# A change to a kernel

A Trainium2 kernel in Tile. Each change is traced through the code before it is run; then its result is given, and at the end why.

## The inputs

From the reference program:

~~~python
D_MODEL = 2048
BATCH = 1
SEQ = 256
DEPTH = 1
N_META = 16
CONV_CH = D_MODEL
CONV_WIDTH = 31
GLA_HEADS = 4
GLA_DK = D_MODEL // 2 // GLA_HEADS
GLA_DV = D_MODEL // GLA_HEADS
GLA_GATE_RANK = 16
GLA_TAU = 16.0
GLA_CHUNK = 64
PEER_HEADS = 8
PEER_NKEYS = 128
PEER_N = PEER_NKEYS * PEER_NKEYS
PEER_DK = 256
PEER_TOPK = 16
PEER_TOKEN_BLOCK = 128
EPS = 1e-6
COL_CONV = 2 * CONV_CH
COL_Q = GLA_HEADS * GLA_DK
COL_K = GLA_HEADS * GLA_DK
COL_V = GLA_HEADS * GLA_DV
COL_R = GLA_HEADS * GLA_DV
COL_A = GLA_GATE_RANK
COL_MERGE = 2 * D_MODEL
COL_TOTAL = COL_CONV + COL_Q + COL_K + COL_V + COL_R + COL_A + COL_MERGE
N_MEM = 256
N_MIXERS = 2
EXPAND = 2
INNER = EXPAND * D_MODEL
XA_HEADS = 4
XA_WIDTH = INNER // 4
XA_DIM = XA_WIDTH // XA_HEADS
MIX_WIDTH = INNER - XA_WIDTH
DN_HEAD_DIM = 128
DN_V_HEADS = MIX_WIDTH // DN_HEAD_DIM
DN_QK_HEADS = DN_V_HEADS // 2
DN_QK_WIDTH = DN_QK_HEADS * DN_HEAD_DIM
DN_CONV = 4
DN_CHUNK = 64
SB_HEAD_DIM = 128
SB_BLOCK = 128
def setup_inputs(seed=0):
    out = dict(first_inputs(seed))
    for name, value in second_inputs(seed + 1).items():
        if name != "x":
            out[name + "_2"] = value
    return out
def setup_inputs(seed=0):
    import zlib
    import numpy as np
    out = dict(_drawn_inputs(seed))
    spreads = {}
    factors = {'conv_ln_g': 2.966,
     'conv_ln_b': 3.087,
     'gla_norm_g': 3.449,
     'norm_g_2': 3.802,
     'mem_norm_g_2': 8.0,
     'xa_q_norm_g_2': 8.0,
     'xa_k_norm_g_2': 8.0,
     'dn_out_norm_g_2': 6.136}
    for name, (base, spread) in spreads.items():
        noise = np.random.default_rng([zlib.crc32(name.encode()), seed]).standard_normal(out[name].shape)
        drawn = base * np.exp(spread * noise) if base else spread * noise
        out[name] = __import__('jax').numpy.asarray(drawn.astype(out[name].dtype))
    for name, factor in factors.items():
        out[name] = (out[name] * factor).astype(out[name].dtype)
    return out
~~~

## The kernel

This version passes the check below. Parts that the changes do not touch are left out, as marked.

~~~python
import math
from contextlib import ExitStack
import concourse.bass as bass
import concourse.tile as tile
from concourse import mybir
F32 = mybir.dt.float32
F32R = mybir.dt.float32r
I32 = mybir.dt.int32
U32 = mybir.dt.uint32
BF = mybir.dt.bfloat16
AF = mybir.ActivationFunctionType
OP = mybir.AluOpType
AX = mybir.AxisListType
PSUM = bass.MemoryType.PSUM
D = 2048
KT = D // 128
NT = 256
NM = 16
# ... lines 19 to 25 left out
class Background:
    def __init__(self):
        self.work = []
        self.busy = False
        self.fine = False
    def add(self, gen, rate):
        self.work.append([gen, rate, 0.0])
        return self.work[-1]
    def tick(self, fine=False):
        if self.busy or fine != self.fine:
            return
        self.busy = True
        for w in list(self.work):
            w[2] += w[1] / 16.0 if fine else w[1]
            while w[2] >= 1.0:
                w[2] -= 1.0
                if next(w[0], StopIteration) is StopIteration:
                    self.work.remove(w)
                    break
        self.busy = False
    def drain(self, item=None):
        self.busy = True
        for w in list(self.work):
            if item is None or w is item:
                for _ in w[0]:
# ... lines 51 to 63 stand in the diff
    hp = ctx.enter_context(pool("hp"))
    st = ctx.enter_context(pool("stream", bufs=2))
    sm = ctx.enter_context(pool("small", bufs=4))
    pxp = ctx.enter_context(ExitStack())
    xp = pxp.enter_context(pool("xp"))
    ps = ctx.enter_context(pool("ps", bufs=2, space=PSUM))
    def acc():
        return ps.tile([128, 512], F32, name="acc", tag="acc", bufs=4)
    def ptp():
# ... lines 73 to 83 stand in the diff
    nc.sync.dma_start(meta, I["meta_tokens"])
    h = hp.tile([128, 2, D], F32, name="h")
    for t in range(2):
        nc.sync.dma_start(h[:, t], I["x"][0, t * 128:(t + 1) * 128, :])
    ident = cst.tile([128, 128], F32, name="ident")
    triu = cst.tile([128, 128], F32, name="triu")
    mneg = cst.tile([128, 128], F32, name="mneg")
    tok = cst.tile([128, 2], F32, name="tok")
    iota_b = cst.tile([128, 16], BF, name="iota_b")
    ones = cst.tile([128, 128], F32, name="ones")
    lev0 = cst.tile([128, 128], F32, name="lev0")
    plv = ctx.enter_context(ExitStack())
# ... lines 96 to 99 left out
    with pool("setup") as su:
        jp = su.tile([128, 128], I32, name="jp")
        G.iota(jp, pattern=[[1, 128]], base=0, channel_multiplier=-1)
        col = su.tile([128, 128], I32, name="col")
        G.iota(col, pattern=[[1, 128]], base=0, channel_multiplier=0)
        row = su.tile([128, 128], I32, name="row")
        G.iota(row, pattern=[[0, 128]], base=0, channel_multiplier=1)
        V.tensor_scalar(ident, jp, 0.0, None, op0=OP.is_equal)
        V.tensor_scalar(triu, jp, 0.0, None, op0=OP.is_ge)
        upper = su.tile([128, 128], F32, name="upper")
        V.tensor_scalar(upper, jp, 0.0, None, op0=OP.is_gt)
        V.tensor_scalar(mneg, triu, 1.0, BIG, op0=OP.subtract, op1=OP.mult)
# ... lines 112 to 116 left out
        V.tensor_tensor(row, row, col, op=OP.bitwise_xor)
# ... lines 118 to 126 left out
        rows = su.tile([5, 128], F32, name="xrows")
# ... lines 128 to 134 left out
        T.transpose(p[:, :5], rows, ident[:5, :5])
        V.tensor_copy(xag, p[:, :5])
        V.tensor_scalar(xag[:, 0:2], xag[:, 0:2], 1.0 / 16.0, None, op0=OP.mult)
# ... lines 138 to 140 left out
    def split_store(hi, lo, src, scale=None):
        if scale is None:
            S.copy(hi, src)
            V.tensor_sub(lo, src, hi)
        else:
            S.activation(hi, src, AF.Copy, scale=scale)
# ... lines 147 to 160 stand in the diff
        lo = st.tile([128] + shape, F32R, name="lo", tag="lo", bufs=HL)
        return hi, lo
    def stream(src, nk, n, tick=True):
        raw = load(src, [nk, n])
        if tick:
            bg.tick()
        for f in range(2):
            hi, lo = split_tiles([nk // 2, n])
            split_store(hi, lo, raw[:, f * (nk // 2):(f + 1) * (nk // 2)])
            yield f * (nk // 2), hi, lo
    def mm3(o, lh, ll, rh, rl, start, stop):
        T.matmul(o, lhsT=lh, rhs=rh, start=start, stop=False)
        T.matmul(o, lhsT=lh, rhs=rl, start=False, stop=False)
        T.matmul(o, lhsT=ll, rhs=rh, start=False, stop=stop)
        if o.shape[-1] > 256:
            bg.tick(True)
        bg.tick(True)
# ... lines 178 to 185 stand in the diff
                    for kk in range(4):
                        k = kg * 8 + k0 + kk
# ... lines 188 to 197 stand in the diff
                    for kk in range(2):
                        k = kg * 4 + k0 + kk
                        mm3(a[t], xh[:, k, ts], xl[:, k, ts], hi[:, kk], lo[:, kk], k == 0, k == nk - 1)
        return a
    def rsqrt(v, shape, wk=None):
        r = (wk or sm).tile(shape, F32, name="rs_r")
        u = (wk or sm).tile(shape, F32, name="rs_u")
        V.tensor_scalar(u.bitcast(I32), v.bitcast(I32), 1, None, op0=OP.logical_shift_right)
        V.tensor_scalar(r.bitcast(I32), u.bitcast(I32), -1.0, float(0x5F3759DF), op0=OP.mult, op1=OP.add)
        V.tensor_scalar(v, v, -0.5, None, op0=OP.mult)
        for _ in range(3):
            V.tensor_mul(u, r, r)
            V.tensor_mul(u, u, v)
            V.scalar_tensor_tensor(r, u, 1.5, r, op0=OP.add, op1=OP.mult)
        return r
    def rstd_of(ss, n, shape, wk=None):
        v = (wk or sm).tile(shape, F32, name="rs_v")
        V.tensor_scalar(v, ss, 1.0 / n, EPS, op0=OP.mult, op1=OP.add)
        return rsqrt(v, shape, wk)
    def square_sums(srcs, junk):
        ss = sm.tile([128, len(srcs)], F32, name="ssn")
        if any(n < 128 for _, n, _ in srcs):
            V.memset(ss, 1.0)
        for i, (x, n, _) in enumerate(srcs):
            S.activation(junk[:n], x, AF.Square, accum_out=ss[:n, i:i + 1])
# ... lines 223 to 230 stand in the diff
            for t, x in enumerate(srcs):
                S.activation(bv[:, q % 2, t], x[:, q * 512:(q + 1) * 512], AF.Copy, scale=rs[:, t:t + 1])
        scale(0)
        yield
        for k in range(KT):
            if k % 4 == 0 and k < 12:
                scale(k // 4 + 1)
            p = (ptp, pmm)[k % 2]()
            for t in range(2):
                T.transpose(p[:, t * 128:(t + 1) * 128], chunk(bv[:, k // 4 % 2, t], k % 4), ident)
            split_store(xh[:, k], xl[:, k], p[:, :NT], gcol(k))
# ... lines 242 to 246 left out
        for i, (_, n, o) in enumerate(toks):
# ... lines 248 to 253 left out
        a = xp.tile([128, KT, n], F32R, name="xh", tag="xh")
        b = xp.tile([128, KT, n], F32R, name="xl", tag="xl")
        return a, b
    w_in = I["w_in"][0]
    xh, xl = x_tiles(NM + NT)
    toks = [(meta, NM, 0), (h[:, 0], 128, NM), (h[:, 1], 128, NM + 128)]
    rB = along(nw1, rstd_of(square_sums(toks, nw1.tile([128, D], F32, name="junk")), D, [128, 3]), toks)
# ... lines 261 to 268 left out
    table = tc.dram_tile([128 * 128 * NT, 1], F32, name="table")
    zq = iter(range(16))
    def zeros(x):
        z = cst.tile([128, 128], F32, name="zero", tag="zero", bufs=1)
        V.tensor_scalar(z.bitcast(I32), x.bitcast(I32), 0, None, op0=OP.bitwise_and)
        nc.gpsimd.dma_start(table.rearrange("(q p a b) o -> q p a (b o)", q=16, p=128, b=128)[next(zq)],
                            z[:, None, :].to_broadcast([128, 16, 128]))
# ... lines 276 to 289 left out
    def log_decays():
# ... lines 291 to 301 left out
        for l, n, o in zip(la, (NM, 128, 128), (0, NM, NM + 128)):
            for c in range(2):
                cs = slice(c * 512, (c + 1) * 512)
# ... lines 305 to 329 left out
    ca = h.rearrange("p a (b t) -> p (a b) t", t=NT)
# ... lines 331 to 369 left out
    bg.drain()
# ... lines 371 to 374 left out
    def gla_core(hd, kT, qT, vt, vm, rs):
        fd = slice(2 * hd, 2 * hd + 2)
        bb = b[:, fd]
        kk = kT[:, :, NM:]
        att = gp.tile([128, 2, 128], F32, name="att")
        p = pmm()
        for c in range(2):
            cs = slice(c * 128, (c + 1) * 128)
# ... lines 383 to 387 left out
        for lv in range(7):
# ... lines 389 to 393 left out
            E = gw.tile([128, 2, NT], F32, name="E")
            Pv = gw.tile([128, 2, NT], F32, name="P")
            b0, b1 = halves(bb)
            e0, e1 = halves(E)
# ... lines 398 to 406 left out
            for c in range(2):
                cs = slice(c * 128, (c + 1) * 128)
# ... lines 409 to 424 left out
        for dst, n, o in ((kdm, NM, 0), (kd0, 128, NM)):
# ... lines 426 to 436 left out
        for c in range(2):
            cs = slice(c * 128, (c + 1) * 128)
# ... lines 439 to 452 left out
            S.activation(sq.rearrange("p d t -> p (d t)"), po, AF.Square, accum_out=ss)
            r = rstd_of(ss, 512, [128, 1])
            V.scalar_tensor_tensor(rs[:, c], po, r, rs[:, c], op0=OP.mult, op1=OP.mult)
            yield
        for f in range(4):
            p = ptp()
            for c in range(2):
                T.transpose(p[:, c * 128:(c + 1) * 128], rs[:, c, f * 128:(f + 1) * 128], ident)
            k = hd * 4 + f
            S.activation(ot[:, k], p[:, :NT], AF.Copy, scale=pcol(GN, k))
# ... lines 463 to 492 stand in the diff
        qT = gw.tile([128, 2, NT], F32, name="qT")
        for f, a in enumerate(proj_w(w_in, C_Q + hd * 256, xh, xl, NT, NM)):
            S.activation(qT[:, f], a, AF.Copy, scale=1.0 / 16.0)
        rs = gw.tile([128, 2, 512], F32, name="rs")
        for t, a in enumerate(proj_a(w_in, 0, KT, C_R + hd * 512, xh, xl, NM)):
            S.activation(rs[:, t], a, AF.Silu)
        vT = [gp.tile([128, NM + NT], F32, name=f"vT{f}") for f in range(4)]
        for g in range(2):
            for f, a in enumerate(proj_w(w_in, C_V + hd * 512 + g * 256, xh, xl, NM + NT)):
                S.copy(vT[2 * g + f], a)
        if core is not None:
            bg.drain(core)
        vt = gp.tile([128, 2, 512], F32, name="vt")
        vm = gp.tile([NM, 512], F32, name="vm")
        for dst, n, o in ((vm, NM, 0), (vt[:, 0], 128, NM), (vt[:, 1], 128, NM + 128)):
            p = ptp()
            for f in range(4):
                T.transpose(p[:n, f * 128:(f + 1) * 128], vT[f][:, o:o + n], ident)
            S.copy(dst, p[:n])
        core = bg.add(gla_core(hd, kT, qT, vt, vm, rs), 3.5)
    bg.drain()
    pgl.close()
    pmx = ctx.enter_context(ExitStack())
    m = pmx.enter_context(pool("mx")).tile([128, 2, D], F32, name="m")
    pot = ctx.enter_context(ExitStack())
    potp = pot.enter_context(pool("oth"))
    oth = potp.tile([128, KT, NT], F32R, name="oth")
    otl = potp.tile([128, KT, NT], F32R, name="otl")
    for q in range(4):
# ... lines 522 to 533 stand in the diff
                T.matmul(p[:, :NT], lhsT=ones, rhs=x, start=True, stop=True)
                return p[:, :NT]
            s8 = ln.tile([128, 4, NT], F32, name="s8")
            V.tensor_add(s8, ca[:, 0:4], ca[:, 4:8])
            V.tensor_add(s8, s8, ca[:, 8:12])
            yield
            V.tensor_add(s8, s8, ca[:, 12:16])
# ... lines 541 to 543 left out
            V.tensor_scalar(mu, total(s8[:, 0]), 1.0 / D, None, op0=OP.mult)
# ... lines 545 to 574 left out
    for cb in range(4):
        cs = slice(cb * 512, (cb + 1) * 512)
# ... lines 577 to 585 left out
    bg.drain()
    pyc = ctx.enter_context(ExitStack())
    yp = pyc.enter_context(pool("yc"))
    ych = yp.tile([128, KT, NT], F32R, name="ych")
    ycl = yp.tile([128, KT, NT], F32R, name="ycl")
    bg.add(conv_parts(ych, ycl), 1.0)
    pg1 = ctx.enter_context(ExitStack())
    g1 = pg1.enter_context(pool("g1")).tile([128, 2, D], F32, name="g1")
    for cb in range(4):
        for t, a in enumerate(proj_a(w_in, 0, KT, C_G + cb * 512, xh, xl, NM)):
            S.activation(g1[:, t, cb * 512:(cb + 1) * 512], a, AF.Tanh, scale=0.5)
        zeros(g1[:, 0, cb * 512:cb * 512 + 128])
    bg.drain()
# ... lines 599 to 606 stand in the diff
    with pool("ycw", bufs=2) as yw:
        for cb in range(4):
            cs = slice(cb * 512, (cb + 1) * 512)
            for t, a in enumerate(proj_a(I["w_conv_out"][0], 0, KT, cb * 512, ych, ycl)):
                u = yw.tile([128, 512], F32, name="u")
                V.scalar_tensor_tensor(u, g1[:, t, cs], 1.0, a, op0=OP.add, op1=OP.mult)
                V.tensor_add(m[:, t, cs], m[:, t, cs], u)
            zeros(u[:, :128])
            for k in range(cb * 4, cb * 4 + 4):
                p = ptp()
                for t in range(2):
                    T.transpose(p[:, t * 128:(t + 1) * 128], m[:, t, k * 128:(k + 1) * 128], ident)
# ... lines 619 to 639 stand in the diff
    xh, xl = x_tiles()
    ss = n2.tile([128, 2], F32, name="ssq")
    V.tensor_reduce(ss, ss4, axis=AX.X, op=OP.add)
    rB = along(n2, rstd_of(ss, D, [128, 2]), [(h[:, 0], 128, 0), (h[:, 1], 128, 128)])
    for k in range(KT):
        xs = n2.tile([128, NT], F32, name="xs", bufs=2)
        V.tensor_mul(xs, hT[:, k], rB)
        split_store(xh[:, k], xl[:, k], xs, n2g[:, k:k + 1])
    pn2.close()
    pcw.close()
    plv.close()
# ... lines 651 to 686 stand in the diff
    gts = tkp.tile([128, 8, 2, 16], F32, name="gts")
    before = []
    def top16(vals, idx, src, work):
        V.max(vals[:, 0:8], src)
        V.max_index(idx[:, 0:8], vals[:, 0:8], src)
        V.match_replace(work, in_to_replace=vals[:, 0:8], in_values=src, imm_value=-3.0e38)
        V.max(vals[:, 8:16], work)
        V.max_index(idx[:, 8:16], vals[:, 8:16], work)
    def choose_head(hd, sc, ts):
        nt, ns = len(ts), len(ts) * 16
        ti = tkp.tile([128, 2, 2, 16], U32, name="ti")[:, :nt]
# ... lines 698 to 712 left out
            w = tkp.tile([128, 112], F32, name="w2")
# ... lines 714 to 732 left out
        V.tensor_tensor(pa[:, 1], fif, sf[:, 0], op=OP.subtract)
        yield
        sg = tkp.tile([128, 2], F32, name="sg")[:, :nt]
        V.tensor_reduce(sg, ge, axis=AX.X, op=OP.add)
        V.reciprocal(sg, sg)
        V.tensor_tensor(ge, ge, sg[:, :, None].to_broadcast([128, nt, 16]), op=OP.mult)
        eq = tkp.tile([128, 2, 32, 16], BF, name="eq")[:, :, :ns]
        V.tensor_tensor(eq, pa[:, :, :, None].to_broadcast([128, 2, ns, 16]),
                        iota_b[:, None, None, :].to_broadcast([128, 2, ns, 16]), op=OP.is_equal)
        for t in range(nt):
            e4 = eq[:, :, t * 16:(t + 1) * 16]
# ... lines 744 to 750 stand in the diff
        for t in ts:
            for s in range(16):
                d = G.indirect_dma_start(
                    out=table, out_offset=bass.IndirectOffsetOnAxis(ap=idx[:, hd, t, s:s + 1].bitcast(U32), axis=0),
                    in_=gts[:, hd, t, s:s + 1], in_offset=None, compute_op=OP.add)
                for hd0, t0, d0 in before:
                    if hd0 == hd or t0 != t:
                        tc.declare_no_dep(d.ins, d0.ins, reason="other tokens, or other experts of a head")
                before.append((hd, t, d))
# ... lines 760 to 767 left out
    with pool("pq") as pq:
        kT = pq.tile([128, 16, 128], F32, name="pkT")
        raw = st.tile([128, 8, 2, 128], F32, name="raw", tag="raw", bufs=RW)
# ... lines 771 to 773 left out
        for g in range(4):
            p = ptp()
            for j in range(4):
                T.transpose(p[:, j * 128:(j + 1) * 128], rk[:, g * 4 + j], ident)
            S.copy(kT[:, g * 4:g * 4 + 4], p.rearrange("p (j n) -> p j n", j=4))
        for g in range(8):
            qT = pq.tile([128, 2, NT], F32, name="pqT", bufs=2)
            for f, a in enumerate(proj_w(I["peer_wq"][0], g * 256, xh, xl, NT, quads=True)):
                S.copy(qT[:, f], a)
            p = pmm()
            for t in range(2):
# ... lines 785 to 818 stand in the diff
        x = xp.tile([128, 2, D], F32, name="memx", tag="xh")
        y = xp.tile([128, D], F32, name="memy", tag="xl")
        for t in range(2):
            nc.gpsimd.dma_start(x[:, t], I["mem_2"][0, t * 128:(t + 1) * 128, :])
        toks = [(x[:, 0], 128, 0), (x[:, 1], 128, 128)]
        ss = square_sums(toks, y)
        yield
# ... lines 826 to 839 stand in the diff
            vm2 = mkp.tile([128, 2, 1024], F32, name="vm2")
            pmt = ctx.enter_context(ExitStack())
            mtp = pmt.enter_context(pool("memt", side="right"))
            nfb = mtp.tile([128, D], F32, name="nfb")
            mh = mtp.tile([128, KT, NT], F32R, name="mh")
# ... lines 845 to 872 stand in the diff
    oxa = xap.tile([128, 2, 1024], F32, name="oxa")
    def heads_norm(wk, a, dst):
        q = wk.tile([128, 512], F32, name="hq", tag="hq")
        S.activation(q, a, AF.Square)
        ss = sm.tile([128, 2], F32, name="ss2")
        V.tensor_reduce(ss, q.rearrange("p (h d) -> p h d", h=2), axis=AX.X, op=OP.add)
        r = rstd_of(ss, 256, [128, 2])
        V.tensor_tensor(dst.rearrange("p (h d) -> p h d", h=2), a.rearrange("p (h d) -> p h d", h=2),
                        r[:, :, None].to_broadcast([128, 2, 256]), op=OP.mult)
    def heads_T(src, dst, f0, g0):
# ... lines 883 to 888 left out
    bg.fine = True
    ctx.enter_context(tc.manual_schedule(engines={mybir.EngineType.PE}))
# ... lines 891 to 893 left out
    xh, xl = x_tiles()
# ... lines 895 to 907 left out
        for _ in range(n):
            yield
        yield from work
    def decays(ds_):
        rws = I["dn_conv_w_2"][0].rearrange("j (f p) -> (j f) p", p=128)
        rows = []
        for n in range(2):
            rows.append(ds_.tile([96, 128], F32, name="drow"))
# ... lines 916 to 921 left out
        wh, wl = split_tiles([KT, 48])
# ... lines 923 to 976 left out
    with ExitStack() as pk:
        kvw = pk.enter_context(pool("kvw", bufs=2, side="right"))
        wkv = I["mem_w_kv_2"][0]
        with pool("norm3") as wk:
# ... lines 981 to 993 left out
            for cb in (0, 1):
                if cb == 1:
                    bg.add(later(5, norm_parts(sq, [h[:, 0], h[:, 1]], r2, lambda k: pcol(NG, k), xh, xl)), 6.0)
                for a in proj_a(wkv, 0, KT, cb * 512, mh, ml):
                    kn = kvw.tile([128, 512], F32, name="kn", bufs=4)
                    heads_norm(kvw, a, kn)
                    ks.append(kn)
# ... lines 1001 to 1006 stand in the diff
            bg.add(heads_T(ks[(cb - 2) * 2:(cb - 1) * 2], km, (cb - 2) * 4, 2), 1.3)
            for t, a in enumerate(proj_a(wkv, 0, KT, cb * 512, mh, ml)):
                S.copy(vm2[:, t, (cb - 2) * 512:(cb - 1) * 512], a)
        bg.drain()
    pmt.close()
    def attend(wk, cb, qs):
        qm = wk.tile([128, 4, 256], F32, name="qm", bufs=1)
        yield from heads_T(qs, qm, 0, 0)
        es, sums = [], []
        for t in range(2):
            p = pmm()
# ... lines 1018 to 1021 left out
            mx = sm.tile([128, 2], F32, name="mx")
# ... lines 1023 to 1056 left out
    def tmp(shape=(128, 4, 128)):
        return wk2.tile(list(shape), F32, name="w", tag="w")
# ... lines 1059 to 1092 left out
        for dst, c in ((q.rk, 0), (q.rq, 1)):
# ... lines 1094 to 1101 left out
        q.be = gp1.tile([128, 4], F32, name="be")
# ... lines 1103 to 1113 left out
    def delta(g, q, vT):
# ... lines 1115 to 1122 left out
        for t in range(2):
            ts = slice(t * 128, (t + 1) * 128)
# ... lines 1125 to 1133 left out
        for t in range(2):
            ts = slice(t * 128, (t + 1) * 128)
# ... lines 1136 to 1140 left out
            for c in range(2):
                for j in range(2):
                    js = slice(2 * j, 2 * j + 2)
                    dst = n_[:, j].rearrange("p c v -> p v c") if c == 0 else qe[:, js]
# ... lines 1145 to 1168 left out
        def compact(x, lv, h):
            c = tmp((128, 256))
            S.copy(c.rearrange("p (n w) -> p n w", w=2 << lv), part(x, lv, h))
            return c
# ... lines 1173 to 1190 left out
        for lv in range(1, 7):
# ... lines 1192 to 1207 left out
            for t in range(2):
# ... lines 1209 to 1216 left out
                up = part(Tm[t], lv, 0)
# ... lines 1218 to 1268 left out
            ss = gp2.tile([128, 4], F32, name="ss4")
# ... lines 1270 to 1295 left out
        for c, c0 in ((0, 1536), (1, 0)):
# ... lines 1297 to 1302 left out
    def values(g):
        vT = gp1.tile([128, 4, NT], F32, name="vT2", bufs=1)
        for v2 in range(2):
            c0 = 3072 + g * 512 + v2 * 256
# ... lines 1307 to 1312 left out
    def attended(g):
        cs = slice((g - 6) * 512, (g - 5) * 512)
# ... lines 1315 to 1318 left out
    def project_out(g, yh, yl, last=False):
        for cb in range(4):
            cs = slice(cb * 512, (cb + 1) * 512)
# ... lines 1322 to 1329 left out
    def attended_y(g):
        y = y_tiles()
        for _ in put_y([oxa[:, t, (g - 6) * 512:(g - 5) * 512] for t in range(2)], *y, None):
            pass
        return y
    with pool("att", bufs=2) as wk:
        qs = [[wk.tile([128, 512], F32, name=f"qn{cb}{t}", bufs=1) for t in range(2)] for cb in range(2)]
        queries(wk, 0, qs[0])
        queries(wk, 1, qs[1])
        att = bg.add(attend(wk, 0, qs[0]), 3.3)
        kq = keys_queries(0)
        bg.drain(att)
        bg.add(attend(wk, 1, qs[1]), 3.3)
# ... lines 1343 to 1348 stand in the diff
        q = kq
        main = bg.add(delta(g, q, vT), (3.0, 3.0, 3.0, 3.0, 3.0, 2.35)[g])
        if g == 0:
            attended(6)
        else:
# ... lines 1354 to 1356 left out
            end = bg.add(ending(prev, zs, y), 1.5)
# ... lines 1358 to 1366 left out
        else:
            bg.drain(end)
            project_out(g - 1, *y)
        if g < 5:
            bg.drain()
# ... lines 1372 to 1375 left out
    bg.drain(main)
    bg.add(wrap_up(q, zs), 1.5)
    project_out(7, *y)
    bg.drain()
    y = y_tiles()
    for _ in y_out(q, y):
# ... lines 1382 to 1388 left out
def kernel(**inputs):
    import numpy as _np
    import concourse.bacc as _bacc
    import concourse.tile as _tile
    from concourse import mybir as _mybir
    from concourse.bass_utils import run_bass_kernel_spmd as _run
    nc = _bacc.Bacc("TRN2", target_bir_lowering=False, num_devices=1)
    arrays, args = {}, {}
    for name in _INS:
        a = _np.ascontiguousarray(inputs[name])
        arrays[f"in_{name}_dram"] = a
        args[name] = nc.dram_tensor(f"in_{name}_dram", a.shape, _mybir.dt.from_np(a.dtype), kind="ExternalInput").ap()
    outs = []
# ... lines 1402 to 1408 stand in the diff
~~~

## The check

Each version is built for the chip and then run in the instruction-level simulator with its race detector on. The run must end, and the outputs must be finite and agree with the reference within bounds. A version can fail by a data race, a semaphore race, a deadlock, NaN or inf, wrong values, a read of memory that it has not written, or a refusal by the build. The simulator fills memory that was never written with NaN and refuses most reads of bytes that still belong to an earlier tile. Tile gives a tile its slot at its first write; tiles of one tag take their slots in the order in which the code first writes them, while other ready work may be reordered; a deadlock over slots is found when the kernel is built. The race detector takes semaphore waits and drains, with what follows from them, as order. Queue order serves between TensorE's matmuls and transposes, except in the row-tile case below; on another engine it does not order a compute instruction's write after an earlier compute instruction's read, whatever the distance. It also counts as data races, when nothing orders them, two engines on one PSUM bank and 32-partition quadrant, reads included; two matmuls from different row tiles of one tiling mode into one bank and quadrant; and two Pool instructions in which different Q7 cores both read or both write the same 16 partitions, the cores being counted from each operand's start partition. A wait on an engine's compute instruction covers its earlier compute instructions. Most reads of SBUF or PSUM bytes last written under another tensor's name are refused, padding included.

## Change 1, to the kernel above

~~~diff
--- before.py
+++ after.py
@@ -51,13 +51,13 @@
                     pass
                 self.work.remove(w)
         self.busy = False
-def build(tc, I, out):
+def build(tc, I, out, dbg=None, stop=None):
     nc = tc.nc
     V, S, T, G = nc.vector, nc.scalar, nc.tensor, nc.gpsimd
     ctx = ExitStack()
     with ctx:
-        _build(tc, nc, V, S, T, G, ctx, I, out)
-def _build(tc, nc, V, S, T, G, ctx, I, out):
+        _build(tc, nc, V, S, T, G, ctx, I, out, dbg or {}, stop)
+def _build(tc, nc, V, S, T, G, ctx, I, out, dbg, stop):
     def pool(name, bufs=1, **kw):
         return tc.tile_pool(name=name, bufs=bufs, reuse_waits="tile", **kw)
     cst = ctx.enter_context(pool("cst"))
@@ -73,11 +73,18 @@
         return ps.tile([128, 512], F32, name="tp", tag="tp", bufs=2)
     def pmm():
         return ps.tile([128, 512], F32, name="mm", tag="mm", bufs=2)
+    def show(name, ap):
+        if name in dbg:
+            nc.sync.dma_start(dbg[name], ap)
     bg = Background()
     HL = 4
     RW = 4
     HB = 10
     CH = 2.5
+    ND = 40
+    NS = 112
+    NR = 128
+    RD = 4
     pn1 = ctx.enter_context(ExitStack())
     nw1 = pn1.enter_context(pool("norm1"))
     meta = nw1.tile([NM, D], F32, name="meta", bufs=1)
@@ -147,14 +154,8 @@
             V.scalar_tensor_tensor(lo, src, scale, hi.bitcast(F32), op0=OP.mult, op1=OP.subtract)
     def load(src, shape):
         raw = st.tile([128] + shape, F32, name="raw", tag="raw", bufs=RW)
-        if isinstance(src, list):
-            for q, x in enumerate(src):
-                nc.sync.dma_start(raw[q * 32:(q + 1) * 32], x)
-        elif len(src.shape) == 4:
-            for g in range(2):
-                nc.sync.dma_start(raw[:, g * 4:g * 4 + 4], src[:, g])
-        else:
-            nc.sync.dma_start(raw, src)
+        for dst, x in src(raw) if callable(src) else [(raw, src)]:
+            nc.sync.dma_start(dst, x)
         return raw
     def split_tiles(shape):
         hi = st.tile([128] + shape, F32R, name="hi", tag="hi", bufs=HL)
@@ -178,8 +179,11 @@
     def proj_w(w, c0, xh, xl, nt, t0=0, quads=False):
         a = [acc() for _ in range(2)]
         for kg in range(2):
-            src = w[kg * 1024:(kg + 1) * 1024, c0:c0 + 256]
-            src = src.rearrange("(g p k) n -> p g k n", g=2, k=4) if quads else src.rearrange("(k p) n -> p k n", p=128)
+            src = w[kg * 1024:(kg + 1) * 1024, c0:c0 + 256].rearrange("(k p) n -> p k n", p=128)
+            if quads:
+                v = w[:, c0:c0 + 256].rearrange("(r j p k) n -> r j p k n", r=4, j=4, k=4)
+                src = lambda raw: [(raw[r * 32:(r + 1) * 32, j * 4:j * 4 + 4], v[r, kg * 2 + j])
+                                   for j in range(2) for r in range(4)]
             for k0, hi, lo in stream(src, 8, 256):
                 for f in range(2):
                     fs = slice(f * 128, (f + 1) * 128)
@@ -188,10 +192,13 @@
                         mm3(a[f][:, :nt], hi[:, kk, fs], lo[:, kk, fs], xh[:, k, t0:t0 + nt], xl[:, k, t0:t0 + nt],
                             k == 0, k == KT - 1)
         return [x[:, :nt] for x in a]
-    def proj_a(w, r0, nk, c0, xh, xl, t0=0):
+    def proj_a(w, r0, nk, c0, xh, xl, t0=0, quad=None):
         a = [acc() for _ in range(2)]
         for kg in range(nk // 4):
             src = w[r0 + kg * 512:r0 + (kg + 1) * 512, c0:c0 + 512].rearrange("(k p) n -> p k n", p=128)
+            if quad is not None:
+                v = w[kg * 512:(kg + 1) * 512].rearrange("(k p) (r j n) -> k j p r n", p=128, r=4, j=4)
+                src = lambda raw: [(raw[:, k].rearrange("p (r n) -> p r n", r=4), v[k, quad]) for k in range(4)]
             for k0, hi, lo in stream(src, 4, 512):
                 for t in range(2):
                     ts = slice(t0 + t * 128, t0 + (t + 1) * 128)
@@ -223,8 +230,6 @@
         return ss
     def chunk(x, k):
         return x[:, k * 128:(k + 1) * 128]
-    def chunk4(x, k):
-        return x.rearrange("p (g c k) -> p g k c", g=4, k=4)[:, k // 4, k % 4]
     def norm_parts(buf, srcs, rs, gcol, xh, xl):
         bv = buf.rearrange("p (b t c) -> p b t c", b=2, t=2)
         def scale(q):
@@ -463,30 +468,38 @@
             yield
     U = I["peer_u"][0]
     CR = 6.3
-    PRE = [1, 3, 4]
+    PRE = [4, 5, 6, 7, 12, 13, 14, 15, 16, 17, 18, 19]
     NU = len(PRE)
     UA = 1
-    utd = tc.dram_tile([NU, 4, 128, 4, 512], F32, name="utd")
-    def u_rows(q, kg):
-        return load([U[q * 512:(q + 1) * 512, kg * 512 + r * 128:kg * 512 + (r + 1) * 128]
-                     .rearrange("(b p) d -> p b d", p=32) for r in range(4)], [16, 128])
-    def turn(dst, raw, kk):
-        V.transpose(dst.rearrange("p (b e) -> p b e", b=16), raw.rearrange("p b (e k) -> p k b e", k=4)[:, kk])
+    utd = tc.dram_tile([NU, 128, KT, 128], F32, name="utd")
+    def fetch(dst, rows, ids):
+        G.indirect_dma_start(out=dst, out_offset=None, in_=rows,
+                             in_offset=bass.IndirectOffsetOnAxis(ap=ids.bitcast(U32), axis=0))
+    def u_rows(e):
+        if e < ND:
+            return load(lambda raw: [(raw[r * 32:(r + 1) * 32], U[e * 128:(e + 1) * 128, r * 512:(r + 1) * 512]
+                                      .rearrange("(b p) d -> p b d", p=32)) for r in range(4)], [4, 512])
+        raw = load(lambda raw: [], [4, 512])
+        for n in range(4):
+            fetch(raw[:, n], U.rearrange("e (r f) -> (e r) f", r=4), ids["u"][:, n, e - ND:e - ND + 1])
+        return raw
+    def turn(dst, raw, j):
+        V.transpose(dst.rearrange("p k (b e) -> p k b e", b=4),
+                    raw.rearrange("p b (j e k) -> p j k b e", j=4, k=4)[:, j])
     def u_ahead(up):
-        for i, q in enumerate(PRE):
-            for kg in range(4):
-                raw = u_rows(q, kg)
-                for k2 in range(2):
-                    tu = up.tile([128, 2, 512], F32, name="tua")
-                    for k in range(2):
-                        turn(tu[:, k], raw, k2 * 2 + k)
-                    nc.gpsimd.dma_start(utd[i, kg, :, k2 * 2:k2 * 2 + 2], tu)
-                    yield
+        for i, e in enumerate(PRE):
+            raw = u_rows(e)
+            for f in range(2):
+                tu = up.tile([128, 8, 128], F32, name="tua")
+                for j in range(2):
+                    turn(tu[:, j * 4:j * 4 + 4], raw, f * 2 + j)
+                nc.gpsimd.dma_start(utd[i, :, f * 8:f * 8 + 8], tu)
+                yield
     upl = pgl.enter_context(pool("ua"))
     core = None
     for hd in range(GH):
         if hd == UA:
-            bg.add(u_ahead(upl), 8 * NU / (12.0 * (4 - UA)) * 1.05)
+            bg.add(u_ahead(upl), 2 * NU / (12.0 * (4 - UA)) * 1.05)
         kT = gw.tile([128, 2, NM + NT], F32, name="kT")
         for f, a in enumerate(proj_w(w_in, C_K + hd * 256, xh, xl, NM + NT)):
             S.copy(kT[:, f], a)
@@ -522,12 +535,14 @@
         fs = slice(q * 4, q * 4 + 4)
         split_store(oth[:, fs], otl[:, fs], ot[:, fs])
     phg.close()
+    show("oth", oth.bitcast(F32))
     phg, hgp, hgw = conv_pools()
     hg = hgp.tile([128, 16 - FA, 14 + NM + NT], F32, name="hg")
     V.memset(hg[:, :, :14], 0.0)
     def conv():
         yield from taps(hg, FA, 16 - FA)
         phg.close()
+        show("ca", ca)
         with pool("ln", side="right") as ln:
             def total(x):
                 p = pmm()
@@ -599,8 +614,9 @@
     pn2 = ctx.enter_context(ExitStack())
     n2 = pn2.enter_context(pool("norm2", side="right"))
     n2g = n2.tile([128, KT], F32, name="n2g")
-    nc.gpsimd.dma_start(n2g.rearrange("p (g k) -> p g k", g=4),
-                        I["norm2_g"][0].rearrange("(g p k) -> p g k", g=4, k=4))
+    for r in range(4):
+        nc.gpsimd.dma_start(n2g[r * 32:(r + 1) * 32].rearrange("p (j k) -> p j k", j=4),
+                            I["norm2_g"][0, r * 512:(r + 1) * 512].rearrange("(j p k) -> p j k", j=4, k=4))
     ss4 = n2.tile([128, 2, 4], F32, name="ss4")
     mth = xp.tile([128, KT, NT], F32R, name="mth", tag="xh")
     mtl = xp.tile([128, KT, NT], F32R, name="mtl", tag="xl")
@@ -619,21 +635,30 @@
                 split_store(mth[:, k], mtl[:, k], p[:, :NT], half)
     pg1.close()
     pyc.close()
+    show("m", m)
     hT = pn2.enter_context(pool("hT", side="right")).tile([128, KT, NT], F32, name="hT")
     if True:
-        for cb in range(4):
-            cs = slice(cb * 512, (cb + 1) * 512)
-            for t, a in enumerate(proj_a(I["w_out"][0], 0, KT, cb * 512, mth, mtl)):
-                hc = h[:, t, cs]
-                V.tensor_add(hc, hc, a)
-                S.activation(n2.tile([128, 512], F32, name="junk", bufs=2), hc, AF.Square,
-                             accum_out=ss4[:, t, cb:cb + 1])
-            zeros(h[:, 0, cb * 512:cb * 512 + 128])
-            for k in range(cb * 4, cb * 4 + 4):
+        for j in range(4):
+            hq = []
+            for t, a in enumerate(proj_a(I["w_out"][0], 0, KT, 0, mth, mtl, quad=j)):
+                hc = h[:, t].rearrange("p (r j n) -> p r j n", r=4, j=4)[:, :, j]
+                x = n2.tile([128, 512], F32, name="hq", bufs=3)
+                xr = x.rearrange("p (r n) -> p r n", r=4)
+                V.tensor_tensor(xr, hc, a.rearrange("p (r n) -> p r n", r=4), op=OP.add)
+                S.activation(n2.tile([128, 512], BF, name="junk", bufs=1), x, AF.Square, accum_out=ss4[:, t, j:j + 1])
+                hq.append(x)
+            zeros(hq[0][:, :128])
+            for k in range(4):
                 p = ptp()
                 for t in range(2):
-                    T.transpose(p[:, t * 128:(t + 1) * 128], chunk4(h[:, t], k), ident)
-                S.copy(hT[:, k], p[:, :NT])
+                    T.transpose(p[:, t * 128:(t + 1) * 128], hq[t].rearrange("p (n k) -> p k n", k=4)[:, k], ident)
+                S.copy(hT[:, j * 4 + k], p[:, :NT])
+            for t in range(2):
+                S.copy(h[:, t].rearrange("p (r j n) -> p r j n", r=4, j=4)[:, :, j],
+                       hq[t].rearrange("p (r n) -> p r n", r=4))
+    show("h1", h)
+    if stop == "b1":
+        return
     pmx.close()
     pxp.close()
     xp = ctx.enter_context(pool("xq"))
@@ -651,36 +676,41 @@
     NQ = 32
     Vv = I["peer_v"][0]
     pge = ctx.enter_context(ExitStack())
-    gel = pge.enter_context(pool("gel", bufs=HB, side="right"))
+    gel = pge.enter_context(pool("gel", bufs=ND // 2 - 8, side="right"))
     tup = pge.enter_context(pool("tu", bufs=2, side="right"))
+    pg8 = ctx.enter_context(ExitStack())
+    gel8 = pg8.enter_context(pool("gel8", bufs=8, side="right"))
     gels = {}
-    def u_parts(q, kg):
-        if q in PRE:
-            yield from stream(utd[PRE.index(q), kg], 4, 512, False)
+    def u_parts(e):
+        if e in PRE:
+            for k0, hi, lo in stream(utd[PRE.index(e)], KT, 128, False):
+                yield k0, hi, lo
             return
-        raw = u_rows(q, kg)
-        for k2 in range(2):
-            hi, lo = split_tiles([2, 512])
-            tu = tup.tile([128, 2, 512], F32, name="tu")
-            for kk in range(2):
-                turn(tu[:, kk], raw, k2 * 2 + kk)
+        raw = u_rows(e)
+        for f in range(2):
+            hi, lo = split_tiles([8, 128])
+            tu = tup.tile([128, 8, 128], F32, name="tu")
+            for j in range(2):
+                turn(tu[:, j * 4:j * 4 + 4], raw, f * 2 + j)
             split_store(hi, lo, tu)
-            yield k2 * 2, hi, lo
-    def hidden(q):
-        a = [pmm() for _ in range(2)]
-        for kg in range(4):
-            for k0, hi, lo in u_parts(q, kg):
-                for e in range(4):
-                    es = slice(e * 128, (e + 1) * 128)
-                    for kk in range(2):
-                        k = kg * 4 + k0 + kk
-                        mm3(a[e // 2][:, e % 2 * NT:(e % 2 + 1) * NT], hi[:, kk, es], lo[:, kk, es], xh[:, k], xl[:, k],
-                            k == 0 and e % 2 == 0, k == KT - 1 and e % 2 == 1)
-            yield
-        g = gel.tile([128, 4, NT], F32, name="gel")
+            yield f * 8, hi, lo
+    ids = {}
+    def hidden(e2):
+        a = pmm()
         for e in range(2):
-            S.activation(g[:, e * 2:e * 2 + 2], a[e].rearrange("p (e t) -> p e t", e=2), AF.Gelu)
-        gels[q] = g
+            for k0, hi, lo in u_parts(e2 * 2 + e):
+                for kk in range(8):
+                    k = k0 + kk
+                    mm3(a[:, e * NT:(e + 1) * NT], hi[:, kk], lo[:, kk], xh[:, k], xl[:, k],
+                        k == 0 and e == 0, k == KT - 1 and e == 1)
+            if e == 0:
+                yield
+        g = (gel8 if e2 < 8 else gel).tile([128, 2, NT], F32, name="gel")
+        S.activation(g, a.rearrange("p (e t) -> p e t", e=2), AF.Gelu)
+        gels[e2] = g
+        yield
+    pix = ctx.enter_context(ExitStack())
+    ixp = pix.enter_context(pool("ix"))
     ptk = ctx.enter_context(ExitStack())
     tkp = ptk.enter_context(pool("tk"))
     idx = tkp.tile([128, 8, 2, 16], I32, name="idx")
@@ -744,7 +774,7 @@
             V.tensor_tensor(e4, e4, tf[:, t, :, None, :].to_broadcast([128, 2, 16, 16]), op=OP.mult)
         ii = tkp.tile([128, 2, 32], F32, name="ii")[:, :, :ns]
         V.tensor_reduce(ii, eq, axis=AX.X, op=OP.add)
-        V.scalar_tensor_tensor(ii[:, 0], ii[:, 1], 128.0, ii[:, 0], op0=OP.mult, op1=OP.add)
+        V.scalar_tensor_tensor(ii[:, 0], ii[:, 0], 128.0, ii[:, 1], op0=OP.mult, op1=OP.add)
         for t in range(nt):
             V.tensor_scalar(idx[:, hd, ts[t]], ii[:, 0, t * 16:(t + 1) * 16], 256.0, tok[:, ts[t]:ts[t] + 1], op0=OP.mult, op1=OP.add)
         yield
@@ -785,34 +815,121 @@
                 for j in range(2):
                     T.matmul(p[:, (t * 2 + j) * 128:(t * 2 + j + 1) * 128], lhsT=qT[:, j, t * 128:(t + 1) * 128],
                              rhs=kT[:, 2 * g + j], start=True, stop=True)
-            sc = tkp.tile([128, 2, 2, 128], F32, name="sc", bufs=8)
+            sc = tkp.tile([128, 2, 2, 128], F32, name="sc", bufs=7)
             S.copy(sc, p.rearrange("p (t j n) -> p t j n", t=2, j=2))
             scs.append(sc)
             if g == 0:
                 bg.add(choose(), CH)
-    for q in range(HB):
-        for _ in hidden(q):
+    for e2 in range(ND // 2):
+        for _ in hidden(e2):
             bg.tick()
     bg.drain()
     ptk.close()
+    def compact():
+        ev = rdp.tile([128, NR], I32, name="ev", bufs=1)
+        G.iota(ev, pattern=[[128, NR]], base=0, channel_multiplier=1)
+        rev = rdp.tile([128, NR], F32, name="rev", bufs=1)
+        V.tensor_scalar(rev, ev, -1.0, 128.0 * NR, op0=OP.mult, op1=OP.add)
+        used = rdp.tile([128, NR], F32, name="used", bufs=1)
+        cum = rdp.tile([128, NR + 1], F32, name="cum", bufs=1)
+        V.memset(cum[:, ND:ND + 1], float(ND))
+        order = tc.dram_tile([128 * NR, 1], I32, name="order")
+        put = []
+        for c in range(ND, NR, RD):
+            cs = slice(c, c + RD)
+            rd = rdp.tile([128, RD, NT], F32, name="rd")
+            nc.gpsimd.dma_start(rd, table.rearrange("(i p t) o -> p i (t o)", p=128, t=NT)[:, cs])
+            mx = rdp.tile([128, RD], F32, name="mx")
+            V.tensor_reduce(mx, rd, axis=AX.X, op=OP.max)
+            V.tensor_scalar(used[:, cs], mx, 0.0, None, op0=OP.is_gt)
+            for k in range(c, c + RD):
+                V.tensor_add(cum[:, k + 1:k + 2], cum[:, k:k + 1], used[:, k:k + 1])
+            p = pmm()
+            T.matmul(p[:, :RD], lhsT=triu, rhs=used[:, cs], start=True, stop=False)
+            T.matmul(p[:, :RD], lhsT=ones, rhs=cum[:, cs], start=False, stop=True)
+            V.scalar_tensor_tensor(mx, used[:, cs], -1.0, rev[:, cs], op0=OP.add, op1=OP.mult)
+            pos = rdp.tile([128, RD], I32, name="pos")
+            V.scalar_tensor_tensor(pos, p[:, :RD], -1.0, mx, op0=OP.add, op1=OP.subtract)
+            for k in range(RD):
+                d = G.indirect_dma_start(
+                    out=order, out_offset=bass.IndirectOffsetOnAxis(ap=pos[:, k:k + 1].bitcast(U32), axis=0),
+                    in_=ev[:, c + k:c + k + 1], in_offset=None)
+                for d0 in put:
+                    tc.declare_no_dep(d.ins, d0.ins, reason="other places")
+                put.append(d)
+            yield
+        p = pmm()
+        T.matmul(p[:, :1], lhsT=ones, rhs=cum[:, NR:NR + 1], start=True, stop=True)
+        ids["n"] = ixp.tile([128, 1], I32, name="count")
+        V.tensor_copy(ids["n"], p[:, :1])
+        n = NR - ND
+        rows = rdp.tile([n, 128], I32, name="rows", bufs=1)
+        nc.gpsimd.dma_start(rows, order.rearrange("(b p) o -> b (p o)", p=128)[ND:])
+        yield
+        of = rdp.tile([n, 128], F32, name="of", bufs=1)
+        V.tensor_copy(of, rows)
+        oq = rdp.tile([n, 4, 4, 32], F32, name="oq", bufs=1)
+        for r in range(4):
+            V.tensor_scalar(oq[:, :, r], of.rearrange("b (n e) -> b n e", n=4), 4.0, float(r), op0=OP.mult, op1=OP.add)
+        p = ptp()
+        for k in range(4):
+            T.transpose(p[:, k * n:(k + 1) * n], oq[:, k].rearrange("b r e -> b (r e)"), ident[:n, :n])
+        ids["u"] = ixp.tile([128, 4, n], I32, name="iu")
+        V.tensor_copy(ids["u"], p[:, :4 * n].rearrange("p (k b) -> p k b", k=4))
+        p = ptp()
+        T.transpose(p[:, :n], of, ident[:n, :n])
+        ids["g"] = ixp.tile([128, n], I32, name="ig")
+        V.tensor_copy(ids["g"], p[:, :n])
+        ids["v"] = ixp.tile([128, 2, n], I32, name="iv")
+        for k in range(2):
+            V.tensor_scalar(ids["v"][:, k], p[:, :n], 2.0, float(k), op0=OP.mult, op1=OP.add)
+        yield
     pwt = ctx.enter_context(ExitStack())
-    wp = pwt.enter_context(pool("wt", bufs=4))
+    wp = pwt.enter_context(pool("wt", bufs=8))
     pww = pwt.enter_context(ExitStack())
     ww = pww.enter_context(pool("wtw", bufs=2))
-    def weigh(q):
-        wh = wp.tile([128, 4, NT], F32R, name="wh")
-        wl = wp.tile([128, 4, NT], F32R, name="wl")
-        gq = ww.tile([128, 4, NT], F32, name="gq")
-        nc.gpsimd.dma_start(gq, table.rearrange("(p i t) o -> p i (t o)", p=128, t=NT)[:, q * 4:q * 4 + 4])
-        for e2 in range(2):
-            es = slice(e2 * 2, e2 * 2 + 2)
-            wf = ww.tile([128, 2, NT], F32, name="wf", bufs=1)
-            V.tensor_mul(wf, gels[q][:, es], gq[:, es])
-            split_store(wh[:, es], wl[:, es], wf)
+    def weigh(e2, wp, ww):
+        wh = wp.tile([128, 2, NT], F32R, name="wh")
+        wl = wp.tile([128, 2, NT], F32R, name="wl")
+        gq = ww.tile([128, 2, NT], F32, name="gq")
+        if e2 * 2 < ND:
+            nc.gpsimd.dma_start(gq, table.rearrange("(i p t) o -> p i (t o)", p=128, t=NT)[:, e2 * 2:e2 * 2 + 2])
+        else:
+            for e in range(2):
+                k = e2 * 2 + e - ND
+                fetch(gq[:, e], table.rearrange("(e t) o -> e (t o)", t=NT), ids["g"][:, k:k + 1])
+        V.tensor_mul(gels[e2], gels[e2], gq)
+        split_store(wh, wl, gels[e2])
         return wh, wl
+    def v_parts(e2, hf):
+        if e2 * 2 < ND:
+            return stream(Vv[e2 * 256:(e2 + 1) * 256, hf * 1024:(hf + 1) * 1024].rearrange("(b p) d -> p b d", p=128),
+                          2, 1024)
+        def gather(raw):
+            for e in range(2):
+                k = e2 * 2 + e - ND
+                fetch(raw[:, e], Vv.rearrange("e (h f) -> (e h) f", h=2), ids["v"][:, hf, k:k + 1])
+            return []
+        return stream(gather, 2, 1024)
+    def add_values(e0, ne, hf, cur, ahead=()):
+        a = [[acc() for _ in range(2)] for _ in range(2)]
+        for e2 in range(ne):
+            for e, hi, lo in ahead[e2] if e2 < len(ahead) else v_parts(e0 + e2, hf):
+                wh, wl = cur[e2]
+                for t in range(2):
+                    ts = slice(t * 128, (t + 1) * 128)
+                    for c in range(2):
+                        cs = slice(c * 512, (c + 1) * 512)
+                        mm3(a[t][c], wh[:, e, ts], wl[:, e, ts], hi[:, 0, cs], lo[:, 0, cs],
+                            e2 == 0 and e == 0, e2 == ne - 1 and e == 1)
+            yield e2
+        for t in range(2):
+            for c in range(2):
+                cs = slice(hf * 1024 + c * 512, hf * 1024 + (c + 1) * 512)
+                V.tensor_add(h[:, t, cs], h[:, t, cs], a[t][c])
     def all_hidden():
-        for q in range(HB, NQ):
-            yield from hidden(q)
+        for e2 in range(ND // 2, NS // 2):
+            yield from hidden(e2)
     def memory(nfb, mh, ml):
         g = I["normf_g"]
         nc.gpsimd.dma_start(nfb, bass.AP(tensor=g.tensor, offset=g.offset, ap=[[0, 128], [1, D]]))
@@ -826,14 +943,31 @@
         rs = rstd_of(ss, D, [128, 2])
         yield
         yield from norm_parts(y, [x[:, 0], x[:, 1]], rs, lambda k: pcol(MG, k), mh, ml)
-    cur = [weigh(q) for q in range(4)]
-    bg.add(all_hidden(), 1.0)
-    for g in range(NQ // 4):
+    cur = [weigh(e2, wp, ww) for e2 in range(8)]
+    pg8.close()
+    prd = ctx.enter_context(ExitStack())
+    rdp = prd.enter_context(pool("rd", bufs=3, side="right"))
+    bg.add(compact(), 1.0)
+    VG = NS // 16
+    for g in range(VG):
         nxt = []
-        if g == NQ // 4 - 1:
+        if g == VG - 1:
             bg.drain()
+            ahead = [list(v_parts(g * 8 + e2, 0)) for e2 in range(2)]
             pww.close()
             pge.close()
+            with tc.If(nc.values_load(ids["n"][0:1, 0:1]) > NS * 128):
+                with ExitStack() as more:
+                    gel = more.enter_context(pool("gel2", bufs=2))
+                    tup = more.enter_context(pool("tu2", bufs=2))
+                    w2 = more.enter_context(pool("wt2", bufs=2))
+                    for e2 in range(NS // 2, NR // 2):
+                        for _ in hidden(e2):
+                            pass
+                        c2 = [weigh(e2, w2, w2)]
+                        for hf in range(2):
+                            for _ in add_values(e2, 1, hf, c2):
+                                pass
             pmk = ctx.enter_context(ExitStack())
             mkp = pmk.enter_context(pool("mk", side="right"))
             km = mkp.tile([128, 8, 256], F32, name="km")
@@ -845,28 +979,25 @@
             ml = mtp.tile([128, KT, NT], F32R, name="ml")
             bg.add(memory(nfb, mh, ml), 1.4)
         for hf in range(2):
-            a = [[acc() for _ in range(2)] for _ in range(2)]
-            for e2 in range(8):
-                r0 = (g * 16 + e2 * 2) * 128
-                src = Vv[r0:r0 + 256, hf * 1024:(hf + 1) * 1024].rearrange("(b p) d -> p b d", p=128)
-                for e, hi, lo in stream(src, 2, 1024):
-                    w = e2 * 2 + e
-                    wh, wl = cur[w // 4]
-                    for t in range(2):
-                        ts = slice(t * 128, (t + 1) * 128)
-                        for c in range(2):
-                            cs = slice(c * 512, (c + 1) * 512)
-                            mm3(a[t][c], wh[:, w % 4, ts], wl[:, w % 4, ts], hi[:, 0, cs], lo[:, 0, cs],
-                                w == 0, w == 15)
-                if hf == 1 and e2 % 2 == 1 and g + 1 < NQ // 4:
-                    nxt.append(weigh(g * 4 + 4 + e2 // 2))
-            for t in range(2):
-                for c in range(2):
-                    cs = slice(hf * 1024 + c * 512, hf * 1024 + (c + 1) * 512)
-                    V.tensor_add(h[:, t, cs], h[:, t, cs], a[t][c])
+            for e2 in add_values(g * 8, 8, hf, cur, ahead if g == VG - 1 and hf == 0 else ()):
+                if g == 1 and hf == 0 and e2 == 7:
+                    bg.drain()
+                    prd.close()
+                    bg.add(all_hidden(), 2.0)
+                    rate = bg.work[-1]
+                if hf == 1 and g + 1 < VG:
+                    while g * 8 + 8 + e2 not in gels:
+                        bg.tick()
+                    nxt.append(weigh(g * 8 + 8 + e2, wp, ww))
+            if g == 1 and hf == 1:
+                rate[1] = 1.0
         cur = nxt
     bg.drain()
     pwt.close()
+    pix.close()
+    show("h2", h)
+    if stop == "peer":
+        return
     w2 = I["dn_w_in_2"][0]
     pxa = ctx.enter_context(ExitStack())
     xap = pxa.enter_context(pool("xa"))
@@ -1001,6 +1132,7 @@
             bg.drain()
             for t in range(2):
                 V.tensor_scalar(h[:, t], h[:, t], r[:, t:t + 1], None, op0=OP.mult)
+        show("x2", h)
         ds_ = pk.enter_context(pool("dset", bufs=2))
         bg.add(decays(ds_), 1.3)
         for cb in (2, 3):
@@ -1343,6 +1475,7 @@
         vT = values(0)
         bg.drain()
     pmk.close()
+    show("oxa", oxa)
     gp2 = pd.enter_context(pool("dg", bufs=2))
     wk2 = pd.enter_context(pool("dt", bufs=6))
     for g in range(6):
@@ -1402,7 +1535,7 @@
     for i, (shape, dtype) in enumerate(_OUTS):
         dt = _mybir.dt.from_np(_np.dtype(dtype))
         outs.append(nc.dram_tensor(f"out_{i}_dram", shape, dt, kind="ExternalOutput").ap())
-    with _tile.TileContext(nc, schedule_with_timeline_sim=True) as tc:
+    with _tile.TileContext(nc) as tc:
         build(tc, args, outs[0])
     r = _run(nc, [arrays], core_ids=[0])
     return r.results[0]["out_0_dram"]
~~~

### Trace

1. The diff, in order.
   - `build`/`_build` gain `dbg`, `stop`; `show` is added; constants `ND=40`, `NS=112`, `NR=128`, `RD=4`.
   - `load` takes a callable that returns (dst, src) pairs; tag `raw`.
   - `proj_w` with quads and `proj_a` with `quad` change their DRAM source patterns; `chunk4` is removed.
   - `u_rows`, `turn`, `u_ahead` and `utd` move to blocks of 128 experts.
   - `n2g` is loaded by four DMAs; the `w_out` loop goes by `j`, with tile `hq` (bufs=3) and a BF `junk`.
   - `gel` splits into `gel8` (8) and `gel` (12); `hidden` works per pair, in one PSUM bank.
   - `idx` swaps its halves; `sc` goes to 7 bufs; the `table` view becomes `(i p t)`.
   - `compact`, `order`, pools `ix` and `rd` are new; `weigh`, `v_parts` and `add_values` are new or rewritten.
   - In the last group: `ahead`, then a `tc.If` whose body runs `hidden`, `weigh` and `add_values`.
   - The timeline scheduling flag is dropped.

2. `show` and `stop`: `dbg or {}` is empty and `stop` is None, so no DMA and no early return. Closed.

3. Late binding in the lambdas: `src = lambda raw: [... v[r, kg * 2 + j]]` reads `kg` when `stream` calls `load`, at the first `next` in that same `kg` trip. Correct for kg=0 and 1. `quad` does the same with its own `v`.

4. Feature layout. For `quad=j`, a[:, r*128+n] is output column r*512+j*128+n, and `hc` uses the same `[:, :, j]`. `hq` is read as `(n k)`, so partition r*32+q of `hT[:, j*4+k]` is feature r*512+j*128+4q+k. `n2g[r*32:...]` takes `(j p k)` of the same 512: equal. `proj_w` quads take `(r j p k)`: equal. `turn` turns raw[r*32+p, b, j*128+4e+k] into dst[r*32+e, k, b*32+p]: the same feature, expert b*32+p. All four agree.

5. `hq` has 3 slots. At j=0 two are live; at j=1, t=0 takes the third, and t=1 waits for the first one's readers: its transposes, square, `zeros` and the `S.copy` back. All of those precede j=1's second write. Closed. `zeros` is still called 4 times here, so the calls in this part are unchanged in number.

6. PSUM in `hidden`. Does the second expert block clear the first? Start is `k == 0 and e == 0`. The Trainium skill's PSUM page says a matmul without first_mm overwrites where the bit is clear, and the e=0 start cleared the whole bank. The e=1 columns are first touched with clear bits, so they are overwritten and then accumulated. e=0 is finished by then. Correct.

7. Index change: `ii[:,0]*128 + ii[:,1]`, times 256, plus token. The old view `(p i t)` put the second key on partitions; the new `(i p t)` puts expert i*128+p at that row. `u_rows(e)` takes U rows e*128+b*32+p. Consistent.

8. `compact` by numbers. ev[p,i]=128i+p and rev=16384-ev. First trip c=40: cum[:,40]=40, so `ones` gives 5120, and `triu` adds an inclusive count. A used expert gets pos = count-1, at least 5120. An unused one gets count-1+16384-ev = 16383 minus the unused before it. Both ranges are distinct and together fill 5120..16383. The last trip, c=124, writes cum[:,128], read by the count matmul. `order` rows 40..127 are therefore wholly written before `rows` reads them. The `declare_no_dep` pairs never share an address. Closed.

9. `ids`: four transposes of [88,128] fill 352 of 512 columns. iu[r*32+e,k,b] = 4*order+r, matching `(e r) f`, r=4. `iv` is 2*order+hf, matching `(e h)`. `ig` reads rows of 256 tokens. The largest value, 65535, is exact in fp32. Every index is in bounds.

10. `load(lambda raw: [])` writes nothing; does a read come before data? `fetch(raw[:, n])` for n=0..3 fills all 2048 columns before `turn`. `gather` fills both halves before `split_store`. Closed.

11. `gel` slots. Blocks 8..19 fill the 12 slots; `hidden(20)` waits for `weigh(8)`, traced in g=0, hf=1. `all_hidden` starts at the end of g=1, hf=0 with rate 2.0, two yields per pair: 20..27 in the eight trips of hf=1. Their slots came from 8..15, all weighed in g=0. At rate 1.0, g=2 hf=0 makes 28..31 on the slots of 16..19, weighed in g=1. `weigh(20)` at e2=4 finds `hidden(20)` done. No cycle there. `ids` exist, because `bg.drain()` of `compact` precedes `all_hidden`.

12. Space. `gel` was 10×4 KiB and is now 20×2 KiB; `wh`/`wl` keep 32 KiB; `rd` adds about 18 KiB after the 16 KiB of `gel8` closes, while `wtw` shrank from 10 to 4 KiB. `ix` adds about 2.5 KiB, `sc` returns 2 KiB. The full total cannot be formed from the printed lines.

13. Last group, g=6. `ahead = [list(v_parts(g * 8 + e2, 0)) for e2 in range(2)]`. Each `list` exhausts a `stream` with nk=2, so the loop `for f in range(2)` calls `split_tiles` twice. Two lists give 4 `hi` and 4 `lo` tiles. `split_tiles` uses `bufs=HL`, and the printed value is `HL = 4`. All four slots of each tag are now written and held.

14. Who reads those four? Last of all, `for e, hi, lo in ahead[e2]` in `add_values(g * 8, 8, hf, cur, ahead ...)`, traced after the whole `tc.If` block. Their releases come after those matmuls.

15. Does anything inside the If need a slot of these tags? Yes: first trip e2=56, `hidden(56)` calls `u_parts(112)`; 112 is not in `PRE`, so `hi, lo = split_tiles([8, 128])` and `split_store` writes a fifth `hi`. It needs the slot of ahead[0]'s first `hi`. That slot frees only after matmuls that follow the If.

16. Could the scheduler move those matmuls in front? An If is scheduled as one unit and nothing outside is interleaved with its inside. The matmuls are traced after it, and also accumulate into `acc` tiles: a tag of 4 that `add_values(e2, 1, ...)` inside the If writes earlier in code order. They cannot be first. The runtime count does not matter either, since slots for the body must be allotted at build even when the branch is never taken.

17. Could the slot count be larger than 4 there? `HL` would have to be rebound in an omitted stretch; none of the printed lines does so. `raw` does not block: its four slots are released by the splits themselves, before the If.

18. Remaining places: `values_load` reads `count`, written by `V.tensor_copy` from a ones-matmul over all partitions. `pge.close()` before the inner pools is harmless, since `weigh(55)` was traced in g=5. `gel` and `tup` are rebound in the same scope that `hidden` reads.

19. Weighing: layouts, compaction arithmetic, PSUM flags and `gel` rotation hold. The one fault met is the `hi`/`lo` cycle: four slots held by `ahead` across an If whose body asks for a fifth. It holds on every schedule and would be found while building. What remains open is an unseen change of `HL`. The forecast is a slot deadlock.

Verdict before the run: it deadlocks (chance of passing: 27 in 100).

### Result

The version deadlocked.

~~~text
DeadlockException: Deadlock detected!
Tile memx_27611 (needed by I-27613, InstDMACopy from kernel.py::939) is waiting for a slot of tag 'xh' of pool 'xq' (bufs=1); all of that tag's slots are held by xh_9736.
Tile hi_25479 (needed by I-25455, BassTileConditionalBlock from kernel.py::959) is waiting for a slot of tag 'hi' (without tag= or offset=, a tile's tag is its name) of pool 'stream' (bufs=4); all of that tag's slots are held by hi_25422, hi_25426, hi_25437, hi_25441.
If the tiles on a line above must be live at the same time, raise bufs= for their tag or give some of them another tag.
  line 1538, in kernel: with _tile.TileContext(nc) as tc:
~~~

## Trying a fix

Steps 13 to 15 found it: `hi_25479`, needed by the conditional block I-25455, has no slot because `hi_25422`, `hi_25426`, `hi_25437` and `hi_25441`, likely the two `ahead` lists, hold all four. The repair must leave slots for the body; one list holds two and keeps a prefetch.

~~~diff
--- before.py
+++ after.py
@@ -954,5 +954,5 @@
         if g == VG - 1:
             bg.drain()
-            ahead = [list(v_parts(g * 8 + e2, 0)) for e2 in range(2)]
+            ahead = [list(v_parts(g * 8, 0))]
             pww.close()
             pge.close()
~~~

One list holds two `hi` and two `lo`, so the body rotates through the other two of each: every split is followed by its own matmuls. `add_values` already falls back to `v_parts` past `len(ahead)`. `memx` should get its slot once the block's reads of `xh` are done. No space is added. The risk is a later fault that the build never reached: a race around the branch, or the space of `gel2`, `tu2` and `wt2`. Chance of passing: 71 in 100.

The patched version deadlocked.

~~~text
DeadlockException: Deadlock detected!
Tile memx_27572 (needed by I-27574, InstDMACopy from kernel.py::939) is waiting for a slot of tag 'xh' of pool 'xq' (bufs=1); all of that tag's slots are held by xh_9736.
Tile hi_25464 (needed by I-25440, BassTileConditionalBlock from kernel.py::959) is waiting for a slot of tag 'hi' (without tag= or offset=, a tile's tag is its name) of pool 'stream' (bufs=4); only 2 of that tag's slots are held (by hi_25422, hi_25426), but this control-flow block can't start until as many are free as its body uses.
If the tiles on a line above must be live at the same time, raise bufs= for their tag or give some of them another tag.
  line 1538, in kernel: with _tile.TileContext(nc) as tc:
~~~

### A second try, on top of the first

The first patch fell short: the fault is the same, but the first cause counted wrongly what the block needs. Now `hi_25422` and `hi_25426`, the one list left in `ahead`, hold 2 of the 4 slots of `hi`, and the message says that the block cannot start until as many are free as its body uses. The body's `hidden(56)` to `hidden(63)` and its `add_values` calls write many more than four `hi` tiles, so it likely claims all four slots. Any list made before the block is read only by the `add_values` after it, and thus withholds slots for good. `memx_27572` waits for `xh_9736`, which the body's `hidden` still has to read, so it follows from the first. The repair must hold no `hi` or `lo` across the block: make `ahead` after it, again with two lists.

~~~diff
--- before.py
+++ after.py
@@ -954,5 +954,4 @@
         if g == VG - 1:
             bg.drain()
-            ahead = [list(v_parts(g * 8, 0))]
             pww.close()
             pge.close()
@@ -969,4 +968,5 @@
                             for _ in add_values(e2, 1, hf, c2):
                                 pass
+            ahead = [list(v_parts(g * 8 + e2, 0)) for e2 in range(2)]
             pmk = ctx.enter_context(ExitStack())
             mkp = pmk.enter_context(pool("mk", side="right"))
~~~

Every `hi`, `lo`, `raw`, `acc` and `mm` tile written before the block now has its last reader before it, so all their slots can come free. After it, two lists fill the four slots, and the split for e2=2 waits only for the matmuls on `ahead[0]`, traced earlier. `memx` then follows the block's reads of `xh`. Space is unchanged. What remains is a race or a value fault that the build error hid, around the branch or in `compact`. Chance of passing: 77 in 100.

The patched version passed the check.

With no `hi` or `lo` tile held across the block the build succeeds; the version passed in the simulator, and was not run on a chip. The second try's "must hold no `hi` or `lo` across the block" is more than the runs show: holding four and holding two deadlocked, and holding one was not tried. The patch cures the fault and keeps both lists, but gives up fetching them ahead of the branch. The first try's "so the body rotates through the other two of each" is false: two free slots do not let the block start. Whether it takes three or four remains unproven. The code shows no other place to mend.

## Why change 1 failed

The rule that decides the case comes from the messages, with the language's rule that nothing outside an `If` is interleaved with its inside. A control-flow block starts only when as many slots of a tag are free as its body uses beyond those that tiles used in the body already hold, so a tile that only code after the block still reads may not hold one of them. Spare slots through which the body could rotate are not enough, as the second run showed.

Before the change there was no `tc.If` here, and the loop over `stream(src, 2, 1024)` used each `hi` and `lo` in matmuls before asking for the next.

On a chip. The build stops while the instructions are being ordered, so no program exists and nothing reaches a chip.

The trace in hindsight. The forecast of a slot deadlock was right. Steps 13 to 15 decided it, and step 16 supplied the unit rule. Step 15 put the need too low: it waited for one slot, a fifth `hi`, while the block asks for all the slots its body uses before it starts. With four held both accounts end in the same deadlock. With two held, only the second does.

Step 17 rested on left-out lines for `HL`; the message's `bufs=4` settles that doubt. Step 12 left the full space total open, and the patched version, which takes no space away, was built and passed. The trace missed the second waiting tile, `memx`; it needed no repair of its own.

To carry over. When tiles are prefetched ahead of a `tc.If` and read only after it, count the tag's slots they hold and check whether the block's body writes that tag too. The block needs all the slots its body uses free before it starts, apart from those that tiles used in the body already hold, while the program is being built, even if the branch would never be taken.
